# A change to a kernel

A Trainium2 kernel in raw Bass. Each change is traced through the code before it is run; then its result is given, and at the end why.

## The inputs

From the reference program:

~~~python
D_MODEL = 1024
BATCH = 1
SEQ = 1024
DEPTH = 1
DEC_BATCH = 1
DEC_SEQ = 64
PAST_LEN = 512
CHUNK = 64
Q_BLOCK = 128
H_FOX = 8
HD_FOX = 64
D_FOX = H_FOX * HD_FOX
D_CONV = 512
CONV_WIDTH = 31
CONV_STATE = CONV_WIDTH - 1
H_MEM = 4
HD_MEM = 128
D_MEM = H_MEM * HD_MEM
N_MEM = 256
N_BRANCH = 3
PEER_HEADS = 8
PEER_NKEYS = 128
PEER_N = PEER_NKEYS * PEER_NKEYS
PEER_DK = 256
PEER_TOPK = 16
PEER_TOK_BLOCK = 128
EPS = 1e-6
OFF_Q = 0
OFF_K = OFF_Q + D_FOX
OFF_V = OFF_K + D_FOX
OFF_F = OFF_V + D_FOX
OFF_GLU = OFF_F + H_FOX
OFF_MQ = OFF_GLU + 2 * D_CONV
OFF_G = OFF_MQ + D_MEM
IN_COLS = OFF_G + N_BRANCH * D_MODEL
kernel_name = 'fox_conformer_memory_peer_stream_step'
_drawn_inputs = setup_inputs
def setup_inputs(seed: int = 0) -> dict:
    key = jax.random.key(seed)
    ks = iter(jax.random.split(key, 40))
    def nrm(shape, scale):
        return jax.random.normal(next(ks), shape, jnp.float32) * scale
    def gain(shape):
        return 1.0 + nrm(shape, 0.05)
    L = DEPTH
    return {
        'x_prompt': nrm((BATCH, SEQ, D_MODEL), 1.0),
        'x_sample': nrm((DEC_BATCH, DEC_SEQ, D_MODEL), 1.0),
        'mem_prompt': nrm((BATCH, N_MEM, D_MODEL), 1.0),
        'cache_fox_k': nrm((L, DEC_BATCH, PAST_LEN, H_FOX, HD_FOX), 1.0),
        'cache_fox_v': nrm((L, DEC_BATCH, PAST_LEN, H_FOX, HD_FOX), 1.0),
        'cache_fox_logf': jax.nn.log_sigmoid(2.5 + nrm((L, DEC_BATCH, PAST_LEN, H_FOX), 0.5)),
        'cache_conv': nrm((L, DEC_BATCH, CONV_STATE, D_CONV), 0.5),
        'cache_mem_k': nrm((L, DEC_BATCH, N_MEM, H_MEM, HD_MEM), 1.0),
        'cache_mem_v': nrm((L, DEC_BATCH, N_MEM, H_MEM, HD_MEM), 1.0),
        'norm1_w': gain((L, D_MODEL)),
        'w_in': nrm((L, D_MODEL, IN_COLS), D_MODEL ** -0.5),
        'b_forget': 2.5 + nrm((L, H_FOX), 0.5),
        'fox_q_norm': gain((L, HD_FOX)),
        'fox_k_norm': gain((L, HD_FOX)),
        'w_fox_o': nrm((L, D_FOX, D_MODEL), D_FOX ** -0.5),
        'w_dw': nrm((L, CONV_WIDTH, D_CONV), CONV_WIDTH ** -0.5),
        'b_dw': nrm((L, D_CONV), 0.02),
        'conv_ln_w': gain((L, D_CONV)),
        'conv_ln_b': nrm((L, D_CONV), 0.02),
        'w_conv_o': nrm((L, D_CONV, D_MODEL), D_CONV ** -0.5),
        'mem_norm_w': gain((L, D_MODEL)),
        'w_mem_kv': nrm((L, D_MODEL, 2 * D_MEM), D_MODEL ** -0.5),
        'mem_q_norm': gain((L, HD_MEM)),
        'mem_k_norm': gain((L, HD_MEM)),
        'w_mem_o': nrm((L, D_MEM, D_MODEL), D_MEM ** -0.5),
        'w_out': nrm((L, D_MODEL, D_MODEL), D_MODEL ** -0.5),
        'norm2_w': gain((L, D_MODEL)),
        'peer_w_q': nrm((L, D_MODEL, PEER_HEADS * PEER_DK), D_MODEL ** -0.5),
        'peer_keys1': nrm((L, PEER_HEADS, PEER_NKEYS, PEER_DK // 2), (PEER_DK // 2) ** -0.5),
        'peer_keys2': nrm((L, PEER_HEADS, PEER_NKEYS, PEER_DK // 2), (PEER_DK // 2) ** -0.5),
        'peer_u': nrm((L, PEER_N, D_MODEL), D_MODEL ** -0.5),
        'peer_v': nrm((L, PEER_N, D_MODEL), 0.3),
    }
def setup_inputs(seed=0):
    import zlib
    import numpy as np
    out = dict(_drawn_inputs(seed))
    spreads = {}
    factors = {'cache_fox_logf': 21.532,
     'fox_q_norm': 4.113,
     'b_dw': 2.803,
     'conv_ln_b': 4.258,
     'mem_q_norm': 7.335}
    for name, (base, spread) in spreads.items():
        noise = np.random.default_rng([zlib.crc32(name.encode()), seed]).standard_normal(out[name].shape)
        drawn = base * np.exp(spread * noise) if base else spread * noise
        out[name] = __import__('jax').numpy.asarray(drawn.astype(out[name].dtype))
    for name, factor in factors.items():
        out[name] = (out[name] * factor).astype(out[name].dtype)
    return out
~~~

## The kernel

This version passes the check below. Parts that the changes do not touch are left out, as marked.

~~~python
from contextlib import ExitStack
import concourse.bass as bass
from concourse import mybir
F32 = mybir.dt.float32
U32 = mybir.dt.uint32
ALU = mybir.AluOpType
ACT = mybir.ActivationFunctionType
AX = mybir.AxisListType.X
P = 128
D = 1024
KC = D // P
SEQ = 1024
NT = SEQ // P
SAM = 64
SAMPLE = NT
PAST = 512
TOK = SEQ + P
HF, DF = 8, 64
HM, DM = 4, 128
NMEM = 256
DC = 512
CT = DC // P
CW = 31
HIST = CW - 1
NH, NK, TOPK = 8, 128, 16
NSLOT = NH * TOPK
EPS = 1e-6
MASKED = -1e30
LOWEST = -3.4e38
C_GLU = 3 * HF * DF + HF
C_MQ = C_GLU + 2 * DC
C_G = C_MQ + HM * DM
GATES = 3 * D
S0 = 1
BANK = 512
CONV_OUT = SEQ + HIST + SAM
class Tile:
    def __init__(self, u, b, sample=False, last=False):
        self.u, self.b, self.sample, self.last = u, b, sample, last
        self.n = 2 * u + b
# ... lines 41 to 45 left out
def all_tiles(eng, emit):
# ... lines 47 to 50 left out
    end = Tile(NT // 2 - 1, 1)
    end.before_sample = True
# ... lines 53 to 59 left out
class Chain:
    def __init__(self, eng, sem):
        self.eng, self.sem, self.n = eng, sem, 0
        self.taken = 0
    def step(self, ins):
        ins.then_inc(self.sem, 1)
        self.n = self.n + 1
        self.taken += 1
        return ins
# ... lines 69 to 73 left out
class Phase:
    def __init__(self, nc, tag):
        self.nc, self.tag, self.started = nc, tag, []
        self.stack = ExitStack()
# ... lines 78 to 82 left out
    def sb(self, name, shape, dt=F32):
        return self.stack.enter_context(self.nc.sbuf_tensor(f"{self.tag}_{name}", shape, dt))
    def banks(self, name, n):
        return self.stack.enter_context(self.nc.psum_tensor(f"{self.tag}_{name}_ps", [P, n, BANK], F32))
    def sem(self, name, start=S0):
        sem = self.nc.alloc_semaphore(name=f"{self.tag}_{name}")
        if start:
            self.started.append(sem)
        return sem
    def start(self):
        engines = (self.nc.sync, self.nc.gpsimd, self.nc.scalar, self.nc.tensor, self.nc.vector)
        for k, sem in enumerate(self.started):
            engines[k % len(engines)].sem_inc(sem, S0)
        self.nc.all_engine_barrier()
    def sems(self, name, n, start=S0):
        return [self.sem(f"{name}{i}", start) for i in range(n)]
V_NORM1, V_MEMNORM, V_LNW, V_LNB, V_BDW, V_ROWS = 0, 8, 16, 20, 24, 28
def constants(nc, io, scr, c):
    with Phase(nc, "const") as p:
        rows = p.sb("vec_rows", [V_ROWS, P])
# ... lines 103 to 105 left out
        loaded, zeroed, made, turned, kept = (p.sem(n) for n in ("c_loaded", "c_zeroed", "c_made", "c_turned", "c_kept"))
# ... lines 107 to 144 left out
class Chunk:
    def __init__(self, name, kind, bank, src, width, head=0, gain=None, rows_out=None, turn=None, turned_out=None):
        self.name, self.kind, self.bank, self.src, self.width = name, kind, bank, src, width
        self.head, self.gain, self.rows_out, self.turn, self.turned_out = head, gain, rows_out, turn, turned_out
def project(nc, c, tag, x_tile, vec0, weights, chunks, tiles, xT_out=None, forget=None, a_cols=None):
    with Phase(nc, tag) as p:
# ... lines 151 to 153 left out
        at = 0
# ... lines 155 to 167 left out
        rows = {ch.name: p.sb(f"rows_{ch.name}", [P, BANK]) for ch in chunks if ch.kind != "forget"}
        stage = {ch.name: p.sb(f"turned_{ch.name}", [ch.turn, BANK // ch.turn, P]) for ch in turns if ch.turned_out}
        pT, pC, pX, pY = p.banks(f"pT", 2), p.banks(f"pC", 3), p.banks(f"pX", 2), p.banks(f"pY", 1)
        s_w = {ch.name: p.sem(f"w_{ch.name}_in_sbuf") for ch in chunks}
        s_gain, s_zero = p.sem("gains_in_sbuf"), p.sem("x_pad_zeroed")
# ... lines 173 to 178 left out
        s_open = p.sem("turn_opened")
# ... lines 180 to 189 left out
        def before(ch):
            line = x_users if ch.turn == DF else y_users
            k = line.index(ch)
            return (line[k - 1], 0) if k else (line[-1], 1)
# ... lines 194 to 197 left out
        with nc.Block() as block:
# ... lines 199 to 233 left out
            def _(act):
# ... lines 235 to 244 left out
                def keep_xT(T):
# ... lines 246 to 249 left out
                    for k in range(KC):
                        ins = act.activation(xT[T.b][:, k, :], pT[:, k // 4, (k % 4) * P:(k % 4 + 1) * P], ACT.Copy,
                                             scale=c.vec[:, vec0 + k:vec0 + k + 1])
# ... lines 253 to 314 left out
            def _(dve):
# ... lines 316 to 321 left out
                def emit(T):
                    n = T.n
                    if not T.last:
                        N = T.next()
# ... lines 326 to 376 left out
def decay(nc, io, scr, c):
    NC = PAST // P
    with Phase(nc, "decay") as p:
# ... lines 380 to 383 left out
        zeros = p.sb("scan_zeros", [HF, TOK])
# ... lines 385 to 398 left out
        abs_, exp_, log_, done = (p.sem(n) for n in ("d_abs", "d_exp", "d_log", "d_logf"))
# ... lines 400 to 492 left out
def gates_and_conv(nc, io, scr, c):
    NG = GATES // BANK
    with Phase(nc, "gates") as p:
# ... lines 496 to 500 left out
        s_w = p.sems("gate_w_in_sbuf", NG)
# ... lines 502 to 565 left out
class Unit:
    def __init__(self, q_at, rows, k_at, keys, values, masked, out_tile):
        self.q_at, self.rows, self.k_at, self.keys = q_at, rows, k_at, keys
        self.values, self.masked, self.out_tile = values, masked, out_tile
        self.groups = [values[i:i + 4] for i in range(0, len(values), 4)]
def attention(nc, c, tag, heads, K, dh, q_cols, k_cols, v_tiles, units, loads, out):
    scale = float(dh) ** -0.5
# ... lines 573 to 575 left out
    with Phase(nc, tag) as p:
# ... lines 577 to 583 left out
        S = [p.banks(f"scores{b}", 2) for b in range(2)]
        T = p.banks("turned", 2)
# ... lines 586 to 590 left out
        s_open = p.sem("sample_opened")
        n_loads = len(loads(0, 0))
        class At:
            def __init__(self, i, b, m):
                w = b * U + m
                self.b, self.m, self.unit, self.slot, self.before = b, m, units[m], w % 2, U * i + w // 2
                g = b * n_groups + sum(len(u.groups) for u in units[:m])
                self.group = [((g + k) % 2, n_groups * i + (g + k) // 2) for k in range(len(self.unit.groups))]
# ... lines 599 to 607 left out
        with nc.Block() as block:
            @block.tensor
            def _(pe):
# ... lines 611 to 624 left out
                def rest(i, a):
                    u = a.unit
                    pe.wait_ge(s_exp[a.slot], S0 + a.before + 1)
                    for (g, used), tiles in zip(a.group, u.groups):
# ... lines 629 to 631 left out
                        for k, (vt, keys) in enumerate(tiles):
                            at = (vt - u.values[0][0]) * P
# ... lines 634 to 732 left out
def memory_attention(nc, io, scr, c):
# ... lines 734 to 739 left out
    attention(nc, c, "mem", HM, DM, DM, SEQ + SAM, 2 * NMEM, 2 * M, units, lambda h, b: [
        (("qT",), scr["mqT"][h, :, 0:SEQ + SAM]), (("kT", every, slice(0, NMEM)), scr["mkT"][0, h]),
        (("kT", every, slice(NMEM, 2 * NMEM)), scr["mkT"][1, h]),
        (("v", every, slice(0, M)), v_p[h]), (("v", every, slice(M, 2 * M)), v_c[h])], scr["mem"])
def merge(nc, io, scr, c):
    BK = DC // P
    with Phase(nc, "merge") as p:
# ... lines 747 to 753 stand in the diff
        yn = p.sb("y_normed", [P, DC])
        turned = {n: p.sb(f"{n}_T", [P, BK, P]) for n in ("fox", "mem", "conv")}
        m, part = p.sb("merged", [P, D]), p.sb("gated_part", [P, D])
        mT = p.sb("merged_T", [P, KC, P])
        x2, h2, junk = p.sb("x2", [P, D]), p.sb("h2", [P, D]), p.sb("junk", [P, D])
# ... lines 759 to 765 stand in the diff
        s_ln, s_std, s_yn = p.sem("ln_step"), p.sem("ln_root"), p.sem("y_normed")
        s_prod, s_used = p.sem("product"), p.sems("product_read", 2)
        s_gate, s_sq, s_root, s_h, s_h2 = (p.sem(n) for n in ("gate_step", "x2_squares", "x2_root", "h2_step", "h2"))
        s_open = p.sem("opened")
        s_rstd, s_x2a = p.sem("ln_scale"), p.sem("x2_first_half")
        s_x2out, s_h2out = p.sem("x2_stored"), p.sem("h2_stored")
# ... lines 772 to 774 left out
        with nc.Block() as block:
            @block.sync
            def _(sp):
                for buf, src in ((fox, scr["fox"][0]), (mem, scr["mem"][0]), (y, y_view[:, :, 0:P]), (gates, scr["gates"][0]), (x, x_p[0])):
                    sp.dma_start(buf[0][:], src).then_inc(s_in[0], 16)
                for n in ("w_fox_o", "w_mem_o", "w_conv_o"):
# ... lines 781 to 789 stand in the diff
                    sp.wait_ge(s_x2[b], S0 + T.u)
                    sp.dma_start(fox[b][0:n, :], scr["fox"][T.n, 0:n, :]).then_inc(s_in[b], 16)
                    sp.dma_start(mem[b][0:n, :], scr["mem"][T.n, 0:n, :]).then_inc(s_in[b], 16)
                    sp.dma_start(y[b][:, :, 0:n], y_view[:, :, SEQ + HIST:] if T.sample else y_view[:, :, bass.ts(T.n, P)])\
                        .then_inc(s_in[b], 16)
                    sp.dma_start(gates[b][0:n, :], scr["gates"][T.n, 0:n, :]).then_inc(s_in[b], 16)
                    sp.dma_start(x[b][0:n, :], io["x_sample"][0] if T.sample else x_p[T.n]).then_inc(s_in[b], 16)
                def emit(T):
                    n = SAM if T.sample else P
                    if not T.last:
                        load(T.next())
                    sp.wait_ge(s_x2[T.b], S0 + T.u + 1)
# ... lines 802 to 811 stand in the diff
                def turn_branches(T):
                    n, N = (SAM if T.sample else P), T.n
                    pe.wait_ge(s_in[T.b], S0 + 16 * n_in * (T.u + 1))
                    pe.wait_ge(s_yn, S0 + N)
                    for j in range(CT):
                        ins = pe.transpose(pY[0:n, 0, j * P:(j + 1) * P], y[T.b][:, j, 0:n], c.ident[:])
                    ins.then_inc(s_y, 1)
                    for src, bank, kept, done in ((fox, pF, s_fk, s_f), (mem, pM, s_mk, s_m)):
# ... lines 820 to 822 left out
                        ins.then_inc(done, 1)
                def emit(T):
# ... lines 825 to 830 left out
                    if isinstance(T.u, int) or T.b == 0:
                        pe.wait_ge(s_w, S0 + 64)
# ... lines 833 to 857 left out
            def _(act):
# ... lines 859 to 867 left out
                def emit(T):
# ... lines 869 to 871 left out
                    for k in range(BK):
                        ins = act.activation(turned["conv"][:, k, 0:n], pN[:, 0, k * P:k * P + n], ACT.Silu,
                                             scale=c.vec[:, V_LNW + k:V_LNW + k + 1], bias=c.vec[:, V_LNB + k:V_LNB + k + 1])
# ... lines 875 to 890 left out
            def _(dve):
# ... lines 892 to 905 left out
                def emit(T):
# ... lines 907 to 909 left out
                    step = 10 * N
                    for br, (g_at, use) in enumerate(((0, 0), (2, 1), (1, 2))):
                        for h in range(2):
                            cols = slice(h * BANK, (h + 1) * BANK)
                            dst = m if br == 0 else part
# ... lines 915 to 918 left out
                            step = step + 1
                            dve.wait_ge(s_gate, S0 + step)
                            dve.sem_inc(s_used[h], 1)
                            if br:
                                dve.tensor_tensor(m[0:n, cols], m[0:n, cols], part[0:n, cols], ALU.add).then_inc(s_gate, 1)
                                step = step + 1
                                dve.wait_ge(s_gate, S0 + step)
                    if not T.last:
                        norm_y(T.next())
                    dve.wait_ge(s_x2out, S0 + 16 * N)
                    for h in range(2):
                        cols = slice(h * BANK, (h + 1) * BANK)
                        dve.wait_ge(s_prod, S0 + 8 * N + 6 + h + 1)
                        ins = dve.tensor_tensor(x2[0:n, cols], pP[0:n, h, :], x[b][0:n, cols], ALU.add)
                        if h:
                            ins.then_inc(s_x2[b], 1)
                            dve.wait_ge(s_x2[b], S0 + T.u + 1)
# ... lines 936 to 938 left out
                        dve.sem_inc(s_used[h], 1)
                    dve.wait_ge(s_root, S0 + N + 1)
                    dve.reciprocal(inv[0:n, :], root[0:n, :]).then_inc(s_h, 1)
# ... lines 942 to 966 stand in the diff
        qs, qT = p.sb("q", [P, 2 * NK]), p.sb("q_T", [P, 2, P])
        sc, rep = p.sb("side_scores", [P, 2, NK]), p.sb("side_rest", [P, 2, NK])
        top, topi, topf = p.sb("side_top", [P, 2, TOPK]), p.sb("side_idx", [P, 2, TOPK], U32), p.sb("side_idx_f", [P, 2, TOPK])
        cand, crest = p.sb("pairs", [P, TOPK * TOPK]), p.sb("pairs_rest", [P, TOPK * TOPK])
        best, pos = p.sb("best", [P, TOPK]), p.sb("best_pos", [P, TOPK], U32)
        split, splitf = p.sb("pos_split", [P, 2, TOPK], U32), p.sb("pos_split_f", [P, 2, TOPK])
        hot, pick = p.sb("one_hot", [P, 2 * TOPK * TOPK]), p.sb("picked", [P, 2 * TOPK])
        iota = p.sb("iota", [P, TOPK])
# ... lines 975 to 981 stand in the diff
        s_h2n, s_hcopy, s_hturn, s_hT = (p.sem(n) for n in ("h2_in_sbuf", "h2_copied", "h2_turned", "h2T_kept"))
# ... lines 983 to 1006 stand in the diff
            def _(sp):
                for s, name in enumerate(("peer_keys1", "peer_keys2")):
                    sp.dma_start(u[s][:].rearrange("p (h d) -> p h d", h=NH), io[name][0].rearrange("h k d -> k h d")).then_inc(s_keys, 16)
                sp.dma_start(h2n[:], scr["h2"][0]).then_inc(s_h2n, 16)
                for q in range(4):
                    n = NH * 2 * NK // 4
                    sp.dma_start(wq[:, :, q * n:(q + 1) * n], io["peer_w_q"][0, :, q * n:(q + 1) * n].rearrange("(k p) n -> p k n", p=P))\
                      .then_inc(s_w, 16)
                sp.dma_start(x2[:], scr["x2"][0]).then_inc(s_x2, 16)
                with sp.Fori(0, NT) as t:
                    sp.wait_ge(s_hturn, S0 + t + 1)
                    sp.wait_ge(s_hcopy, S0 + t + 1)
                    sp.dma_start(h2n[:], scr["h2"][t + 1]).then_inc(s_h2n, 16)
                    sp.wait_ge(s_init, S0 + t + 1)
                    sp.dma_start(x2[:], scr["x2"][t + 1]).then_inc(s_x2, 16)
                    sp.wait_ge(s_y, S0 + t + 1)
                    sp.dma_start(y_p[t], y[:]).then_inc(s_yout, 16)
                sp.wait_ge(s_y, S0 + NT + 1)
                sp.dma_start(io["y_sample"][0], y[0:SAM, :]).then_inc(s_yout, 16)
                sp.wait_ge(s_yout, S0 + 16 * (NT + 1))
            @block.gpsimd
# ... lines 1028 to 1053 stand in the diff
                    if h == 0:
                        pe.wait_ge(s_keys, S0 + 32)
                    if h >= 2:
                        pe.wait_ge(s_kkeep, S0 + h - 1)
                    for s in range(2):
                        ins = pe.transpose(pH[:, h % 2, s * P:(s + 1) * P], u[s][:, h * P:(h + 1) * P], c.ident[:])
                    ins.then_inc(s_kturn, 1)
# ... lines 1061 to 1112 stand in the diff
                            ins = pe.transpose(pQT[:, 0, s * P:(s + 1) * P], qs[:, s * NK:(s + 1) * NK], c.ident[:])
                        ins.then_inc(s_qt, 1)
                    else:
                        pe.wait_ge(s_qtk, S0 + R + 1)
                        pe.wait_ge(s_done, S0 + R)
                        for s in range(2):
# ... lines 1119 to 1125 stand in the diff
                    act.wait_ge(s_kturn, S0 + h + 1)
# ... lines 1127 to 1139 stand in the diff
                        act.activation(qs[:], pQ[:, 0, 0:2 * NK], ACT.Copy).then_inc(s_qk, 1)
                    elif part == 1:
                        act.wait_ge(s_qt, S0 + R + 1)
                        act.wait_ge(s_sc, S0 + R)
                        act.activation(qT[:], pQT[:, 0, 0:2 * P].rearrange("p (s t) -> p s t", s=2), ACT.Copy).then_inc(s_qtk, 1)
                    else:
# ... lines 1146 to 1187 stand in the diff
                    s.link(dve.tensor_copy(sc[:], pS[:, 0, 0:2 * NK].rearrange("p (s k) -> p s k", s=2)))
                    carry()
                    for i in range(2):
                        s.step(dve.max(top[:, i, 0:8], sc[:, i, :]))
# ... lines 1192 to 1216 left out
                    dve.tensor_scalar(ebias[:], best[:, 0:1], -1.0, None, ALU.mult).then_inc(s_eb, 1)
# ... lines 1218 to 1221 left out
                    s.link(dve.tensor_scalar(split[:, 1, :], pos[:], TOPK - 1, None, ALU.bitwise_and))
                    s.link(dve.tensor_copy(splitf[:], split[:]))
                    flat = splitf[:].rearrange("p s j -> p (s j)")
                    s.link(dve.tensor_tensor(hot[:].rearrange("p (m a) -> p m a", a=TOPK), flat.unsqueeze(2).broadcast_to([P, 2 * TOPK, TOPK]),
                                             iota[:].unsqueeze(1).broadcast_to([P, 2 * TOPK, TOPK]), ALU.is_equal))
# ... lines 1227 to 1270 stand in the diff
        ("mem_k_prompt", (1, 1, NMEM, HM, DM)), ("mem_v_prompt", (1, 1, NMEM, HM, DM)),
        ("fox_k_sample", (1, 1, SAM, HF, DF)), ("fox_v_sample", (1, 1, SAM, HF, DF)), ("fox_logf_sample", (1, 1, SAM, HF)),
        ("conv_sample", (1, 1, HIST, DC)))
class Constants:
    pass
def build(nc, io, phases=99):
    scr = {name: nc.dram_tensor(f"scr_{name}", shape, F32).ap() for name, shape in (
# ... lines 1278 to 1281 left out
    with ExitStack() as stack:
        c = Constants()
        c.ident = stack.enter_context(nc.sbuf_tensor("identity", [P, P], F32))
        c.vec = stack.enter_context(nc.sbuf_tensor("feature_vectors", [P, V_ROWS], F32))
# ... lines 1286 to 1295 left out
def front(nc, io, scr, c, phases):
    with ExitStack() as stack:
# ... lines 1298 to 1301 left out
        rows = lambda name: io[name].rearrange("l b (t p) h d -> (l b t) p (h d)", p=P)
        mem_k, mem_v = rows("mem_k_prompt"), rows("mem_v_prompt")
        mem_x = io["mem_prompt"][0].rearrange("(t p) d -> t p d", p=P)
        project(nc, c, "memkv", lambda T: mem_x[T.n], V_MEMNORM, io["w_mem_kv"][0], [
            Chunk("mk", "norm", 0, 0, HM * DM, head=DM, gain=io["mem_k_norm"][0], rows_out=lambda T: mem_k[T.n],
                  turn=P, turned_out=lambda T: scr["mkT"][0, :, :, bass.ts(T.n, P)].rearrange("h d t -> d h t")),
# ... lines 1308 to 1344 left out
    arrays, io = {}, {}
# ... lines 1346 to 1348 left out
        io[name] = nc.dram_tensor(f"in_{name}", a.shape, _mybir.dt.from_np(a.dtype), kind="ExternalInput").ap()
    for name, shape in OUTS:
        io[name] = nc.dram_tensor(f"out_{name}", shape, F32, kind="ExternalOutput").ap()
# ... lines 1352 to 1354 left out
~~~

## The check

Each version is built for the chip and then run in the instruction-level simulator with its race detector on. The run must end, and the outputs must be finite and agree with the reference within bounds. A version can fail by a data race, a semaphore race, a deadlock, NaN or inf, wrong values, a read of memory that it has not written, or a refusal by the build. The simulator fills memory that was never written with NaN and refuses most reads of bytes that still belong to an earlier tile.

## Change 1, to the kernel above

~~~diff
--- before.py
+++ after.py
@@ -747,7 +747,6 @@
         w = {n: p.sb(n, [P, BK, D]) for n in ("w_fox_o", "w_mem_o", "w_conv_o")}
         w_out = p.sb("w_out", [P, KC, D])
         gain = p.sb("norm2_gain", [P, D])
-        zeros = p.sb("zeros", [P - SAM, D])
         fox, mem, y, gates, x = ([p.sb(f"{n}{b}", shape) for b in range(2)] for n, shape in (
             ("fox", [P, DC]), ("mem", [P, DC]), ("y", [P, CT, P]), ("gates", [P, GATES]), ("x", [P, D])))
         stats, mv, std, rstd = p.sb("ln_stats", [P, 6]), p.sb("ln_mean_var", [P, 2]), p.sb("ln_std", [P, 1]), p.sb("ln_scale", [P, 1])
@@ -759,7 +758,7 @@
         ss, root, inv = p.sb("x2_sum", [P, 1]), p.sb("x2_root", [P, 1]), p.sb("x2_scale", [P, 1])
         pY, pF, pM, pN = (p.banks(n, 1) for n in ("y_rows", "fox_T", "mem_T", "yn_T"))
         pP, pX = p.banks("products", 2), p.banks("merged_T", 2)
-        s_w, s_gain, s_zero, s_zout = (p.sem(n) for n in ("w_in_sbuf", "gain_in_sbuf", "zeroed", "zeros_stored"))
+        s_w, s_gain = p.sem("w_in_sbuf"), p.sem("gain_in_sbuf")
         s_in, s_x2 = p.sems("tile_in_sbuf", 2), p.sems("x2_done", 2)
         s_y, s_f, s_m, s_ynT, s_mT = (p.sem(n) for n in ("y_turned", "fox_turned", "mem_turned", "yn_turned", "merged_turned"))
         s_fk, s_mk, s_silu, s_mk2 = (p.sem(n) for n in ("foxT_kept", "memT_kept", "silu", "mergedT_kept"))
@@ -781,9 +780,6 @@
                     sp.dma_start(w[n][:], io[n][0].rearrange("(k p) n -> p k n", p=P)).then_inc(s_w, 16)
                 sp.dma_start(w_out[:], io["w_out"][0].rearrange("(k p) n -> p k n", p=P)).then_inc(s_w, 16)
                 sp.dma_start(gain[:], io["norm2_w"][0].partition_broadcast(P)).then_inc(s_gain, 16)
-                sp.wait_ge(s_zero, S0 + 1)
-                for n in ("x2", "h2"):
-                    sp.dma_start(scr[n][SAMPLE, SAM:P, :], zeros[:]).then_inc(s_zout, 16)
                 def load(T):
                     n = SAM if T.sample else P
                     b = T.b
@@ -802,10 +798,12 @@
                     sp.dma_start(scr["x2"][T.n, 0:n, :], x2[0:n, :]).then_inc(s_x2out, 16)
                     sp.wait_ge(s_h2, S0 + T.n + 1)
                     sp.dma_start(scr["h2"][T.n, 0:n, :], h2[0:n, :]).then_inc(s_h2out, 16)
+                    if T.sample:
+                        sp.dma_start(scr["x2"][T.n, n:P, :], x2[0:n, :]).then_inc(s_x2out, 16)
+                        sp.dma_start(scr["h2"][T.n, n:P, :], h2[0:n, :]).then_inc(s_h2out, 16)
                 all_tiles(sp, emit)
-                sp.wait_ge(s_x2out, S0 + 16 * (NT + 1))
-                sp.wait_ge(s_h2out, S0 + 16 * (NT + 1))
-                sp.wait_ge(s_zout, S0 + 32)
+                sp.wait_ge(s_x2out, S0 + 16 * (NT + 2))
+                sp.wait_ge(s_h2out, S0 + 16 * (NT + 2))
             n_in = 5
             @block.tensor
             def _(pe):
@@ -942,25 +940,42 @@
                     dve.wait_ge(s_h, S0 + N + 1)
                     dve.wait_ge(s_h2out, S0 + 16 * N)
                     dve.scalar_tensor_tensor(h2[0:n, :], x2[0:n, :], inv[0:n, 0:1], gain[0:n, :], ALU.mult, ALU.mult).then_inc(s_h2, 1)
-                dve.memset(zeros[:], 0.0).then_inc(s_zero, 1)
                 dve.wait_ge(s_gain, S0 + 16)
                 norm_y(Tile(0, 0))
                 all_tiles(dve, emit)
-RING = 8
+U_RING, V_RING = 8, 16
 ROUND = 2 * TOPK
 GROUP = 4
-GROUPS = ROUND // GROUP
+TURNS = NH // 2
+class Turn:
+    def __init__(self, t, hp):
+        self.sample = t is SAMPLE
+        self.steps = TOPK // 2 if self.sample else TOPK
+        self.number = TURNS * t + hp
+        if self.sample:
+            self.before = ROUND * TURNS * NT + 2 * self.steps * hp
+            self.u_uses = ROUND // U_RING * TURNS * NT + 2 * self.steps // U_RING * hp
+            self.v_uses = ROUND // V_RING * TURNS * NT + 2 * self.steps // V_RING * hp
+            self.groups = ROUND // GROUP * TURNS * NT + 2 * self.steps // GROUP * hp
+        else:
+            B = self.number
+            self.before, self.groups = ROUND * B, ROUND // GROUP * B
+            self.u_uses, self.v_uses = ROUND // U_RING * B, ROUND // V_RING * B
+        self.out = SAM if self.sample else P
+    def former(self, q):
+        return ROUND + self.before - 2 * self.steps + self.steps * (q + 1)
 def experts(nc, io, scr, c):
     with Phase(nc, "peer") as p:
         wq = p.sb("w_q", [P, KC, NH * 2 * NK])
         keysT = p.sb("keys_T", [P, 2 * NH, NK])
-        u = [p.sb(f"u_rows{k}", [P, D]) for k in range(RING)]
-        v = [p.sb(f"v_rows{k}", [P, D]) for k in range(RING)]
+        u = [p.sb(f"u_rows{k}", [P, D]) for k in range(U_RING)]
+        v = [p.sb(f"v_rows{k}", [P, D]) for k in range(V_RING)]
         h2n, h2 = p.sb("h2_next", [P, D]), p.sb("h2", [P, D])
         h2T = p.sb("h2_next_T", [P, KC, P])
         x2, y = p.sb("x2", [P, D]), p.sb("y", [P, D])
-        idx = p.sb("expert_idx", [P, NSLOT], U32)
-        g = p.sb("expert_gate", [P, NSLOT])
+        idx = p.sb("expert_idx", [P, 2, TOPK], U32)
+        g = p.sb("expert_gate", [P, 2, TOPK])
+        twins = p.sb("twin_identity", [P, SAM])
         idx_slot = [p.sb(f"idx_slot{q}", [P, TOPK], U32) for q in range(2)]
         g_slot, dots, gl, wt = ([p.sb(f"{n}{q}", [P, TOPK]) for q in range(2)] for n in ("gate_slot", "dots", "gelu", "weights"))
         diag = [p.sb(f"diag{k}", [P, P]) for k in range(GROUP)]
@@ -975,7 +990,7 @@
         ebias, ex, esum, einv = p.sb("exp_bias", [P, 1]), p.sb("exps", [P, TOPK]), p.sb("exp_sum", [P, 1]), p.sb("exp_scale", [P, 1])
         acc, pQ, pQT, pS, pH = p.banks("acc", 2), p.banks("q", 1), p.banks("q_T", 1), p.banks("scores", 1), p.banks("h2_T", 2)
         s_w, s_keys, s_kturn, s_kkeep, s_iota = (p.sem(n) for n in ("wq_in_sbuf", "keys_in_sbuf", "keys_turned", "keysT_kept", "iota"))
-        s_u, s_v = p.sems("u_gathered", RING, start=0), p.sems("v_gathered", RING, start=0)
+        s_u, s_v = p.sems("u_gathered", U_RING, start=0), p.sems("v_gathered", V_RING, start=0)
         s_dot, s_sum, s_diag = p.sem("dots"), p.sem("sums"), p.sem("diagonals")
         s_gelu, s_wt = p.sem("gelu"), p.sem("weights")
         s_islot, s_gslot = p.sem("idx_copied"), p.sem("gate_copied")
@@ -983,24 +998,40 @@
         s_x2, s_init, s_y, s_yout = (p.sem(n) for n in ("x2_in_sbuf", "sum_started", "y_rows", "y_stored"))
         s_q, s_qk, s_qt, s_qtk, s_sc = (p.sem(n) for n in ("q", "q_kept", "q_turned", "qT_kept", "side_scores"))
         s_route, s_eb, s_ex, s_done = (p.sem(n) for n in ("route_step", "exp_bias", "exps", "routed"))
-        s_open = p.sem("opened")
+        s_twins = p.sem("twins")
         s_carry = p.sem("wait_carried")
         s_pcarry = p.sem("pool_wait_carried")
+        ROUTE_AT = (0, 4, 6)
         ROUTE = 26
         y_p = io["y_prompt"][0].rearrange("(t p) d -> t p d", p=P)
-        def tiles(eng, before, turn, after=lambda t: None, route0=None):
-            before(None, 0)
-            with eng.Fori(0, NH // 2) as hp:
-                turn(None, 0, hp, P)
+        def tiles(eng, start, queries, turn, end):
+            queries(0)
+            turn(None, 0, 0)
             with eng.Fori(0, NT) as t:
-                before(t, t + 1)
-                with eng.Fori(0, NH // 2) as hp:
-                    turn(t, t + 1, hp, P)
-                after(t)
-            before(SAMPLE, None)
-            with eng.Fori(0, NH // 2) as hp:
-                turn(SAMPLE, None, hp, SAM)
-            after(SAMPLE)
+                start(t)
+                with eng.Fori(0, TURNS - 1) as hp:
+                    T = Turn(t, hp)
+                    turn(T, 2 * T.number + 2, 2 * hp + 2)
+                queries(t + 1)
+                T = Turn(t, TURNS - 1)
+                turn(T, 2 * T.number + 2, 0)
+                end(t)
+            start(SAMPLE)
+            with eng.Fori(0, TURNS - 1) as hp:
+                T = Turn(SAMPLE, hp)
+                turn(T, 2 * T.number + 2, 2 * hp + 2)
+            turn(Turn(SAMPLE, TURNS - 1), None, None)
+            end(SAMPLE)
+        nothing = lambda t: None
+        def picked(dst, src, T, copy, sem):
+            if not T.sample:
+                copy(dst, src).then_inc(sem, 1)
+            else:
+                n = T.steps
+                copy(dst[0:SAM, 0:n], src[0:SAM, 0:n]).then_inc(sem, 1)
+                copy(dst[SAM:P, 0:n], src[SAM:P, n:2 * n]).then_inc(sem, 1)
+        def copied(T, q):
+            return 2 * T.number + q + 1 if not T.sample else 2 * TURNS * NT + 2 * (2 * (T.number - TURNS * NT) + q + 1)
         p.start()
         with nc.Block() as block:
             @block.sync
@@ -1028,26 +1059,26 @@
             def _(pool):
                 pool.iota(iota[:], pattern=[[1, TOPK]], base=0, channel_multiplier=0,
                           allow_small_or_imprecise_dtypes=True).then_inc(s_iota, 1)
-                def turn(t, r, hp, rows):
-                    if t is None:
+                def turn(T, R, head):
+                    if T is None:
                         return
-                    B = t * (NH // 2) + hp
                     for q in range(2):
-                        pool.wait_ge(s_done, S0 + NH * t + 2 * hp + q + 1)
-                        pool.wait_ge(s_dot, S0 + ROUND * B + TOPK * (q + 1))
-                        pool.wait_ge(s_sum, S0 + ROUND * B + TOPK * (q + 1))
-                        pool.tensor_copy(idx_slot[q][:], idx[:, bass.ts(2 * hp + q, TOPK)]).then_inc(s_islot, 1)
-                        pool.wait_ge(s_islot, S0 + 2 * B + q + 1)
-                        for j in range(TOPK):
-                            k = j % RING
-                            at = TOPK * q + j
+                        pool.wait_ge(s_done, S0 + 2 * T.number + q + 1)
+                        pool.wait_ge(s_dot, S0 + T.former(q))
+                        pool.wait_ge(s_sum, S0 + T.former(q))
+                        pool.sem_inc(s_pcarry, 1)
+                        picked(idx_slot[q][:], idx[:, q, :], T, pool.tensor_copy, s_islot)
+                        pool.wait_ge(s_islot, S0 + copied(T, q))
+                        for j in range(T.steps):
+                            at = T.steps * q + j
                             for rows_of, table, ring, used in ((u, "peer_u", s_u, s_dot), (v, "peer_v", s_v, s_sum)):
-                                pool.wait_ge(used, S0 + ROUND * B + ROUND + at - RING + 1)
+                                k = at % len(ring)
+                                pool.wait_ge(used, S0 + ROUND + T.before + at - len(ring) + 1)
                                 pool.sem_inc(s_pcarry, 1)
-                                pool.indirect_dma_start(rows_of[k][0:rows, :], None, io[table][0],
-                                                        bass.IndirectOffsetOnAxis(ap=idx_slot[q][0:rows, j:j + 1], axis=0)).then_inc(ring[k], 16)
+                                pool.indirect_dma_start(rows_of[k][:], None, io[table][0],
+                                                        bass.IndirectOffsetOnAxis(ap=idx_slot[q][:, j:j + 1], axis=0)).then_inc(ring[k], 16)
                 pool.wait_ge(s_kturn, S0 + NH)
-                tiles(pool, lambda t, r: None, turn)
+                tiles(pool, nothing, nothing, turn, nothing)
             @block.tensor
             def _(pe):
                 for h in range(NH):
@@ -1061,52 +1092,29 @@
                 pe.wait_ge(s_kkeep, S0 + NH)
                 pe.wait_ge(s_w, S0 + 64)
                 pe.sem_inc(s_sum, ROUND)
-                def before(t, r):
-                    rows = P if r is not None else SAM
-                    if t is not None:
-                        pe.wait_ge(s_x2, S0 + 16 * (t + 1))
-                        pe.wait_ge(s_y, S0 + t)
-                        for h in range(2):
-                            ins = pe.matmul(acc[0:rows, h, :], c.ident[:, 0:rows], x2[:, h * BANK:(h + 1) * BANK],
-                                            start=True, stop=True)
-                        ins.then_inc(s_init, 1)
-                    if r is not None:
-                        pe.wait_ge(s_h2n, S0 + 16 * (r + 1))
-                        pe.wait_ge(s_hT, S0 + r)
+                def start(t):
+                    rows = SAM if t is SAMPLE else P
+                    pe.wait_ge(s_x2, S0 + 16 * (t + 1))
+                    pe.wait_ge(s_y, S0 + t)
+                    for h in range(2):
+                        ins = pe.matmul(acc[0:rows, h, :], c.ident[:, 0:rows], x2[:, h * BANK:(h + 1) * BANK],
+                                        start=True, stop=True)
+                    ins.then_inc(s_init, 1)
+                def queries(t):
+                    pe.wait_ge(s_h2n, S0 + 16 * (t + 1))
+                    pe.wait_ge(s_hT, S0 + t)
+                    for k in range(KC):
+                        ins = pe.transpose(pH[:, k // 4, (k % 4) * P:(k % 4 + 1) * P], h2n[:, k * P:(k + 1) * P], c.ident[:])
+                    ins.then_inc(s_hturn, 1)
+                    pe.wait_ge(s_hT, S0 + t + 1)
+                def route(R, head, part):
+                    if part == 0:
+                        pe.wait_ge(s_qk, S0 + R)
                         for k in range(KC):
-                            ins = pe.transpose(pH[:, k // 4, (k % 4) * P:(k % 4 + 1) * P], h2n[:, k * P:(k + 1) * P], c.ident[:])
-                        ins.then_inc(s_hturn, 1)
-                def turn(t, r, hp, rows):
-                    for q in range(2):
-                        head = 2 * hp + q
-                        if r is not None:
-                            R = NH * r + head
-                            pe.wait_ge(s_hT, S0 + r + 1)
-                            pe.wait_ge(s_qk, S0 + R)
-                            for k in range(KC):
-                                ins = pe.matmul(pQ[:, 0, 0:2 * NK], h2T[:, k, :], wq[:, k, bass.ts(head, 2 * NK)],
-                                                start=(k == 0), stop=(k == KC - 1))
-                            ins.then_inc(s_q, 1)
-                        if t is None:
-                            route(r, q, head, 0)
-                            route(r, q, head, 1)
-                            continue
-                        B = t * (NH // 2) + hp
-                        for j in range(TOPK):
-                            at = TOPK * q + j
-                            if r is not None and j in (5, 9):
-                                route(r, q, head, j // 9)
-                            pe.wait_ge(s_diag, S0 + ROUND + ROUND * B + at + 1)
-                            pe.wait_ge(s_v[j % RING], 16 * (ROUND // RING * B + 2 * q + j // RING + 1))
-                            if rows < P:
-                                pe.sem_inc(s_open, 1)
-                            for h in range(2):
-                                ins = pe.matmul(acc[0:rows, h, :], diag[j % GROUP][0:rows, 0:rows], v[j % RING][0:rows, h * BANK:(h + 1) * BANK],
-                                                start=False, stop=False, skip_group_check=True)
-                            ins.then_inc(s_sum, 1)
-                def route(r, q, head, part):
-                    R = NH * r + head
-                    if part == 0:
+                            ins = pe.matmul(pQ[:, 0, 0:2 * NK], h2T[:, k, :], wq[:, k, bass.ts(head, 2 * NK)],
+                                            start=(k == 0), stop=(k == KC - 1))
+                        ins.then_inc(s_q, 1)
+                    elif part == 1:
                         pe.wait_ge(s_qk, S0 + R + 1)
                         pe.wait_ge(s_qtk, S0 + R)
                         for s in range(2):
@@ -1119,7 +1127,23 @@
                             ins = pe.matmul(pS[:, 0, s * NK:(s + 1) * NK], qT[:, s, :],
                                             keysT[:, bass.ds(2 * head + s, 1), :].rearrange("p o k -> p (o k)"), start=True, stop=True)
                         ins.then_inc(s_sc, 1)
-                tiles(pe, before, turn)
+                def turn(T, R, head):
+                    for q in range(2):
+                        if T is None:
+                            for part in range(3):
+                                route(R + q, head + q, part)
+                            continue
+                        for j in range(T.steps):
+                            at = T.steps * q + j
+                            if R is not None and j in ROUTE_AT:
+                                route(R + q, head + q, ROUTE_AT.index(j))
+                            pe.wait_ge(s_diag, S0 + ROUND + T.before + at + 1)
+                            pe.wait_ge(s_v[at % V_RING], 16 * (T.v_uses + at // V_RING + 1))
+                            for h in range(2):
+                                ins = pe.matmul(acc[0:T.out, h, :], diag[at % GROUP][:, 0:T.out], v[at % V_RING][:, h * BANK:(h + 1) * BANK],
+                                                start=False, stop=False, skip_group_check=True)
+                            ins.then_inc(s_sum, 1)
+                tiles(pe, start, queries, turn, nothing)
             @block.scalar
             def _(act):
                 for h in range(NH):
@@ -1127,13 +1151,12 @@
                     act.activation(keysT[:, 2 * h:2 * h + 2, :], pH[:, h % 2, 0:2 * P].rearrange("p (s k) -> p s k", s=2), ACT.Copy)\
                        .then_inc(s_kkeep, 1)
                 act.sem_inc(s_diag, ROUND)
-                def before(t, r):
-                    if r is not None:
-                        act.wait_ge(s_hturn, S0 + r + 1)
-                        act.wait_ge(s_q, S0 + NH * r)
-                        act.activation(h2T[:], pH[:].rearrange("p a (k t) -> p (a k) t", t=P), ACT.Copy).then_inc(s_hT, 1)
-                def route(r, head, part):
-                    R = NH * r + head
+                act.wait_ge(s_twins, S0 + 1)
+                def queries(t):
+                    act.wait_ge(s_hturn, S0 + t + 1)
+                    act.wait_ge(s_q, S0 + NH * t)
+                    act.activation(h2T[:], pH[:].rearrange("p a (k t) -> p (a k) t", t=P), ACT.Copy).then_inc(s_hT, 1)
+                def route(R, part):
                     if part == 0:
                         act.wait_ge(s_q, S0 + R + 1)
                         act.wait_ge(s_qt, S0 + R)
@@ -1146,42 +1169,48 @@
                         act.wait_ge(s_eb, S0 + R + 1)
                         act.wait_ge(s_done, S0 + R)
                         act.activation(ex[:], best[:], ACT.Exp, bias=ebias[:, 0:1], accum_out=esum[:]).then_inc(s_ex, 1)
-                def turn(t, r, hp, rows):
+                def turn(T, R, head):
                     for q in range(2):
-                        head = 2 * hp + q
-                        for k in range(TOPK // GROUP):
-                            if t is not None:
-                                B = t * (NH // 2) + hp
-                                at = TOPK * q + GROUP * k
-                                cols = slice(GROUP * k, GROUP * (k + 1))
-                                act.wait_ge(s_dot, S0 + ROUND + ROUND * B + at + GROUP)
-                                act.activation(gl[q][0:rows, cols], dots[q][0:rows, cols], ACT.Gelu).then_inc(s_gelu, 1)
-                                act.wait_ge(s_wt, S0 + GROUPS * B + TOPK // GROUP * q + k + 1)
-                                for j in range(GROUP):
-                                    act.wait_ge(s_sum, S0 + ROUND + ROUND * B + at + j - GROUP + 1)
-                                    act.activation(diag[j][0:rows, 0:rows], c.ident[0:rows, 0:rows], ACT.Copy,
-                                                   scale=wt[q][0:rows, GROUP * k + j:GROUP * k + j + 1]).then_inc(s_diag, 1)
-                            if r is not None and k < 2:
-                                route(r, head, k)
-                        if r is not None:
-                            route(r, head, 2)
-                tiles(act, before, turn)
+                        if T is None:
+                            for part in range(3):
+                                route(R + q, part)
+                            continue
+                        for k in range(T.steps // GROUP):
+                            at = T.steps * q + GROUP * k
+                            cols = slice(GROUP * k, GROUP * (k + 1))
+                            act.wait_ge(s_dot, S0 + ROUND + T.before + at + GROUP)
+                            act.activation(gl[q][:, cols], dots[q][:, cols], ACT.Gelu).then_inc(s_gelu, 1)
+                            act.wait_ge(s_wt, S0 + T.groups + T.steps // GROUP * q + k + 1)
+                            for j in range(GROUP):
+                                act.wait_ge(s_sum, S0 + ROUND + T.before + at + j - GROUP + 1)
+                                eye = twins[:] if T.sample else c.ident[:]
+                                act.activation(diag[j][:, 0:T.out], eye, ACT.Copy,
+                                               scale=wt[q][:, GROUP * k + j:GROUP * k + j + 1]).then_inc(s_diag, 1)
+                            if R is not None and k < 2:
+                                route(R + q, k)
+                        if R is not None:
+                            route(R + q, 2)
+                def end(t):
+                    rows = SAM if t is SAMPLE else P
+                    done = ROUND * TURNS * (t + 1) if t is not SAMPLE else ROUND * TURNS * NT + TOPK * TURNS
+                    act.wait_ge(s_sum, S0 + ROUND + done)
+                    act.wait_ge(s_yout, S0 + 16 * t)
+                    act.activation(y[0:rows, :], acc[0:rows, :, :].rearrange("p a n -> p (a n)"), ACT.Copy).then_inc(s_y, 1)
+                tiles(act, nothing, queries, turn, end)
             @block.vector
             def _(dve):
                 dve.sem_inc(s_dot, ROUND)
                 dve.wait_ge(s_iota, S0 + 1)
-                def before(t, r):
-                    if t is not None:
-                        rows = P if r is not None else SAM
-                        dve.wait_ge(s_dot, S0 + ROUND + ROUND * (NH // 2) * t)
-                        dve.wait_ge(s_h2n, S0 + 16 * (t + 1))
-                        dve.tensor_copy(h2[:], h2n[:]).then_inc(s_hcopy, 1)
-                        dve.wait_ge(s_hcopy, S0 + t + 1)
-                        carry()
+                dve.tensor_tensor(twins[:], c.ident[:, 0:SAM], c.ident[:, SAM:P], ALU.add).then_inc(s_twins, 1)
+                def start(t):
+                    dve.wait_ge(s_dot, S0 + ROUND + ROUND * TURNS * t)
+                    dve.wait_ge(s_h2n, S0 + 16 * (t + 1))
+                    dve.tensor_copy(h2[:], h2n[:]).then_inc(s_hcopy, 1)
+                    dve.wait_ge(s_hcopy, S0 + t + 1)
+                    carry()
                 def carry():
                     dve.sem_inc(s_carry, 1)
-                def route(r, head):
-                    R = NH * r + head
+                def route(R, q, former):
                     s = Chain(dve, s_route)
                     s.n = ROUTE * R
                     dve.wait_ge(s_sc, S0 + R + 1)
@@ -1227,44 +1256,36 @@
                     hot4 = hot[:].rearrange("p (s j a) -> p s j a", s=2, a=TOPK)
                     s.link(dve.tensor_tensor(hot4, hot4, topf[:].unsqueeze(2).broadcast_to([P, 2, TOPK, TOPK]), ALU.mult))
                     s.link(dve.tensor_reduce(pick[:], hot[:].rearrange("p (m a) -> p m a", a=TOPK), AX, ALU.add))
-                    if not (isinstance(r, int) and r == 0):
-                        dve.wait_ge(s_islot, S0 + NH * (r - 1) + head + 1)
-                    s.step(dve.scalar_tensor_tensor(idx[:, bass.ts(head, TOPK)], pick[:, 0:TOPK], float(NK), pick[:, TOPK:], ALU.mult, ALU.add))
+                    if former is not None:
+                        dve.wait_ge(s_islot, S0 + copied(former, q))
+                        dve.wait_ge(s_gslot, S0 + copied(former, q))
+                    s.step(dve.scalar_tensor_tensor(idx[:, q, :], pick[:, 0:TOPK], float(NK), pick[:, TOPK:], ALU.mult, ALU.add))
                     dve.wait_ge(s_ex, S0 + R + 1)
                     s.link(dve.reciprocal(einv[:], esum[:]))
-                    dve.tensor_scalar(g[:, bass.ts(head, TOPK)], ex[:], einv[:, 0:1], None, ALU.mult).then_inc(s_done, 1)
+                    dve.tensor_scalar(g[:, q, :], ex[:], einv[:, 0:1], None, ALU.mult).then_inc(s_done, 1)
                     assert s.taken == ROUTE, s.taken
-                def turn(t, r, hp, rows):
+                def turn(T, R, head):
                     for q in range(2):
-                        head = 2 * hp + q
-                        if t is not None:
-                            B = t * (NH // 2) + hp
-                            dve.wait_ge(s_done, S0 + NH * t + head + 1)
-                            dve.wait_ge(s_wt, S0 + GROUPS * B)
-                            dve.tensor_copy(g_slot[q][:], g[:, bass.ts(head, TOPK)]).then_inc(s_gslot, 1)
-                            dve.wait_ge(s_diag, S0 + ROUND * B + TOPK * (q + 1))
-                            for j in range(TOPK):
-                                k = j % RING
-                                at = TOPK * q + j
-                                dve.wait_ge(s_u[k], 16 * (ROUND // RING * B + 2 * q + j // RING + 1))
-                                dve.tensor_tensor_reduce(u[k][0:rows, :], u[k][0:rows, :], h2[0:rows, :], 1.0, 0.0, ALU.mult, ALU.add,
-                                                         dots[q][0:rows, j:j + 1]).then_inc(s_dot, 1)
+                        if T is not None:
+                            dve.wait_ge(s_done, S0 + 2 * T.number + q + 1)
+                            picked(g_slot[q][:], g[:, q, :], T, dve.tensor_copy, s_gslot)
+                            dve.wait_ge(s_diag, S0 + T.former(q))
+                            for j in range(T.steps):
+                                at = T.steps * q + j
+                                k = at % U_RING
+                                dve.wait_ge(s_u[k], 16 * (T.u_uses + at // U_RING + 1))
+                                dve.tensor_tensor_reduce(u[k][:], u[k][:], h2[:], 1.0, 0.0, ALU.mult, ALU.add,
+                                                         dots[q][:, j:j + 1]).then_inc(s_dot, 1)
                                 if j % GROUP == GROUP - 1:
                                     n = j // GROUP
                                     cols = slice(GROUP * n, GROUP * (n + 1))
-                                    dve.wait_ge(s_gelu, S0 + GROUPS * B + TOPK // GROUP * q + n + 1)
+                                    dve.wait_ge(s_gelu, S0 + T.groups + T.steps // GROUP * q + n + 1)
                                     if n == 0:
-                                        dve.wait_ge(s_gslot, S0 + 2 * B + q + 1)
-                                    dve.tensor_tensor(wt[q][0:rows, cols], gl[q][0:rows, cols], g_slot[q][0:rows, cols], ALU.mult)\
-                                       .then_inc(s_wt, 1)
-                        if r is not None:
-                            route(r, head)
-                def after(t):
-                    rows = P if t is not SAMPLE else SAM
-                    dve.wait_ge(s_sum, S0 + ROUND + ROUND * (NH // 2) * (t + 1))
-                    dve.wait_ge(s_yout, S0 + 16 * t)
-                    dve.tensor_copy(y[0:rows, :], acc[0:rows, :, :].rearrange("p a n -> p (a n)")).then_inc(s_y, 1)
-                tiles(dve, before, turn, after)
+                                        dve.wait_ge(s_gslot, S0 + copied(T, q))
+                                    dve.tensor_tensor(wt[q][:, cols], gl[q][:, cols], g_slot[q][:, cols], ALU.mult).then_inc(s_wt, 1)
+                        if R is not None:
+                            route(R + q, q, T)
+                tiles(dve, start, nothing, turn, nothing)
 OUTS = (("y_prompt", (1, SEQ, D)), ("y_sample", (1, SAM, D)),
         ("fox_k_prompt", (1, 1, SEQ, HF, DF)), ("fox_v_prompt", (1, 1, SEQ, HF, DF)), ("fox_logf_prompt", (1, 1, SEQ, HF)),
         ("conv_prompt", (1, 1, HIST, DC)),
~~~

### Trace

1. The hunks, in order.
- Merge: `zeros`, `s_zero`, `s_zout` and the memset go. The sample tile's `x2[0:n]` and `h2[0:n]` are stored a second time into scratch rows `n:P`, and the final waits become `16 * (NT + 2)`.
- `U_RING` 8, `V_RING` 16, class `Turn`; the sample has 8 steps on 128 partitions.
- `v` grows to 16 tiles; `idx` and `g` shrink to `[P, 2, TOPK]`; `twins` and `s_twins` are new; `s_open` goes.
- `tiles`: routing runs one turn ahead instead of one tile; `picked`, `copied`.
- Pool, PE, ACT and DVE turns are rewritten; the `acc` to `y` copy moves to ACT; DVE drops `dve.wait_ge(s_wt, S0 + GROUPS * B)`.

2. Merge. The extra stores follow the `s_x2` and `s_h2` waits and write disjoint DRAM rows. Each semaphore gets 9 + 1 DMAs, and 16·(8+2) = 160 matches. All 128 rows of sample scratch are written before `experts` reads them.

3. SBUF per partition in `experts`, in bytes: `wq` 65536, `keysT` 8192, `u` 32768, `v` 65536, `h2n`/`h2`/`h2T`/`x2`/`y` 20480, `diag` 2048, `qs`/`qT`/`sc`/`rep`/`cand`/`crest` 6144, `hot` 2048, `ident` 512, `vec` 112, small tiles about 2300. The total is near 205,700 (201 KiB). The Trainium skill, "SBUF — State Buffer", leaves about 208 KiB usable, so about 7 KiB is spare. Constants in lines 1286 to 1295 are left out.

4. Counts. Turns are numbered 0..35, the sample being 32..35. Routes: R = 0, 1 first, then turn n routes 2n+2+q, ending at 71; turn 35 routes nothing. Turn n waits `s_done` ≥ 2n+q+1, which route 2n+q gives.
Sample: `before` = 1024+16hp, `u_uses` = 128+2hp, `v_uses` = 64+hp, `groups` = 256+4hp. These fit 16 steps, with each u slot used twice and each v slot once. `copied`: prompt 2n+q+1, sample 64+2(2hp+q+1), two copies each. ACT `end`: 128(t+1), and sample 1024+64 = 1088.

5. Is `former` right at the seam? Prompt: `before`+16(q+1), which after the ROUND preload means half q of the previous turn is finished. Sample hp=0: 32+1024−16+8(q+1) = 1048 and 1056. The last prompt turn's q=0 half ends at 32+1008 = 1040 and its q=1 half at 1056, so both are covered, and both are reached by turn 31. Sample hp=1: 1064 and 1072, the ends of hp=0's halves.

6. Deadlock between routing and steps? PE at j=0 issues the q matmul, needing `s_qk` ≥ R from the previous half. At j=4 it waits `s_qk` R+1: ACT gives it after group k=0, whose diagonals wait `s_sum` only for steps of the previous half. At j=6 it waits `s_qtk` R+1: ACT gives it after group k=1, whose diagonal j waits `s_sum` ≥ 32+before+at+j−3 with at=4, meaning PE steps 0..3, already issued. Steps 4 and 5 need diagonals of k=1, written before that.
PE also waits `s_done` ≥ R, from the DVE route at the end of the previous half. That route needs ACT part 2, after ACT's last group, which needs only `s_dot`, `s_wt` and PE steps up to 11. Pool's u gather at step `at` waits for dot at−8 and the v gather for sum at−16. With the sample's 8 steps, j = 0, 4, 6 and k = 0, 1 all exist, so no cycle forms.

7. `queries(t+1)`. PE waits `s_h2n` ≥ 16(t+2). SP issues that load after `s_hturn` t+1 and `s_hcopy` t+1 (DVE `start(t)`). The next load waits for `s_hturn` t+2 and `s_hcopy` t+2, so `h2n` holds tile t+1 for both readers. ACT waits `s_q` ≥ 8(t+1): the third turn of tile t routes up to R = 8t+7, a count of 8t+8. PE's trailing `s_hT` wait guards the new `h2T`. SP's order (h2n, x2, y) blocks nothing, since the `s_y` wait comes last.

8. `idx[:, q]` and `g[:, q]`. Route R+q in turn T overwrites half q after `s_islot` and `s_gslot` reach `copied(T, q)`, the copies of the same turn. The readers wait `s_done`; the `idx` write precedes a `s.link` before that increment, as before. Pool's write of `idx_slot[q]` waits `s_dot` and `s_sum` at `former(q)`, whose producers waited on the gather semaphores.

9. Does dropping the `s_wt` wait leave `g_slot[q]` unordered? The earlier reader is `tensor_tensor(wt[q], gl[q], g_slot[q])` on DVE in turn n−1, and the copy comes before the `s_diag` wait. Same-engine order alone is not relied on. After those products DVE runs route 2n+q, whose chained steps DVE waits on, and then the `s_done` ≥ 2n+q+1 wait. That route also waits `s_ex` R+1, from ACT part 2, issued after ACT waited `s_wt` ≥ groups+…+k+1 for the last group of half q. So product → `s_wt` → ACT → `s_ex` → DVE → `s_done` is an explicit chain. Every turn 0..34 routes, so the chain exists for turns 1..35, and turn 0 has no earlier reader.

10. `dots`, `wt`, `gl`. DVE waits `s_diag` ≥ `former(q)` before rewriting `dots[q]` and `wt[q]`; those diagonals follow the gelu reads on ACT through `s_wt`. ACT rewrites `gl[q]` after having waited `s_wt` for the earlier product. `diag[j]` is rewritten after `s_sum` for step at+j−4.

11. `acc` on ACT. It reads after `s_sum` covers the tile and `s_yout` ≥ 16t frees `y`. PE's `start(t)` waits `s_y` ≥ t before the `start=True` matmul. The other PSUM tensors sit in other banks. For the sample, `start=True` covers partitions 0..63 and the accumulating matmuls write those same partitions, as `diag[..][:, 0:64]` gives 64 outputs from K=128.

12. Sample values. Rows 64..127 duplicate rows 0..63, so both halves route alike. `picked` gives the lower rows slots 0..7 and the upper rows slots 8..15, in columns 0..7; source and destination start at partition 64 together. `twins[p, m]` is 1 at p=m and p=m+64, so out[m] sums both experts. Both of its inputs start at partition 0, `ident` comes from the constants phase, and ACT waits `s_twins`. Only columns 0..7 of the slots are read.

13. Build shape. The old code carried `pe.sem_inc(s_open, 1)` for the sample after two waits with register values; it is removed, while Pool gains an `s_pcarry` increment after three waits. The PE prompt path always had the same two waits before a matmul. What these increments guard against in the builder is not printed, and the Trainium skill does not say. Semaphores grow by 8.

14. Weighing. No step reaches a fault. The riskiest new access is the `g_slot[q]` copy without its old wait, closed by `dve.wait_ge(s_ex, S0 + R + 1)` and `dve.wait_ge(s_done, S0 + 2 * T.number + q + 1)`. Remaining risk lies in the SBUF margin and the removed `s_open`. The forecast is a pass.

Verdict before the run: it passes the check (chance of passing: 66 in 100).

### Result

The version failed with a data race.

~~~text
RaceCondition: Serialization hazard (Pool instruction with Q7 core 4 reading SBUF partitions 64-79 then Pool instruction with Q7 core 0 reading SBUF partitions 64-79): the earlier instruction completes at semaphore $105 >= 2048 and engine Pool has only waited for $105 >= 2032 when the current instruction issues; two Q7 cores both reading, or both writing, the same 16 SBUF partitions at the same time can corrupt data and hang the Pool engine (seen on trn2 hardware). Make the Pool engine wait for the earlier instruction's completion before it issues the current one.
Earlier instruction:
I-7283 :  PL DMACopy out=[dt.float32@peer_u_rows0_set:[[1024, 128], [1, 1024]]] in=[dt.float32@in_peer_u_set:[[1024, 16384], [1, 1024]], dt.uint32@peer_idx_slot1_set+8:[[16, 128], [1, 1]], R[Pool_last_index_7281]] queue=qPoolDynamic mode=Copy oob_is_err=True cce_op=AluOpType.bypass single_packet=False ant_dge_precooked=False  update:S[peer_u_gathered0]+=16
Current instruction:
I-7395 :  PL TensorCopy out=[dt.uint32@peer_idx_slot0_set+1024:[[16, 64], [1, 8]]] in=[dt.uint32@peer_expert_idx_set+2056:[[32, 64], [1, 8]]]  update:S[peer_idx_copied]++1
~~~

## Trying a fix

The message pairs a gather with a copy. `idx_slot1` +8 in `peer_u_rows0` is step 24 of prompt turn 31, completing `u_gathered0` at 4·32·16 = 2048. `expert_idx` +2056 is row 64, column 8: the second copy in `picked` for the sample's q=0. Cores count from the operand's start partition, so that copy puts core 0 on partitions 64-79, where the gather had core 4. Pool has waited `s_dot` only to `T.former(0)` = 1048, 1016 real steps, ending at step 23. Slot 0 was last used there at step 16, hence 2032. The added line `copy(dst[SAM:P, 0:n], ...)` sets this off; q=1 and later turns repeat it, and v gathers lag too. Before each sample copy, both counts must cover every issued gather: `ROUND + T.before + T.steps * q`. Only Pool needs this, so `former` stays unchanged for DVE.

~~~diff
--- before.py
+++ after.py
@@ -1065,6 +1065,7 @@
                     for q in range(2):
                         pool.wait_ge(s_done, S0 + 2 * T.number + q + 1)
-                        pool.wait_ge(s_dot, S0 + T.former(q))
-                        pool.wait_ge(s_sum, S0 + T.former(q))
+                        settled = ROUND + T.before + T.steps * q if T.sample else T.former(q)
+                        pool.wait_ge(s_dot, S0 + settled)
+                        pool.wait_ge(s_sum, S0 + settled)
                         pool.sem_inc(s_pcarry, 1)
                         picked(idx_slot[q][:], idx[:, q, :], T, pool.tensor_copy, s_islot)
~~~

At the seam both waits become 1056, all 1024 prompt steps, so slot 0's 2048 is covered, as are the v gathers; later halves wait for 1064, 1072 and so on. Those steps need only gathers already issued, and no route they depend on needs the next index copy, so no cycle forms. The existing `s_islot` wait holds the following gathers behind the upper copy. No space or semaphore is added. The remaining risk is a second fault in the sample turns that this one hid. Chance of passing: 84 in 100.

The patched version passed the check.

The run confirms that the longer Pool waits remove the reported overlap and reveal no second fault; the patched version was not run on a chip. It cures the fault, since each upper copy now follows every earlier gather. "Before each sample copy, both counts must cover every issued gather" is too wide: only the copy starting at partition 64 needs the longer wait, and it needs only the completion of the earlier gathers, not the dots and sums that use their rows. The lower copy is held too, and the sample's gathers no longer overlap the previous half's unfinished steps.

## Why change 1 failed

The message's rule decides the case: two Q7 cores must not both read, or both write, the same 16 partitions at once, and a wait by Pool for the earlier instruction's completion separates them. Before the change, `pool.tensor_copy(idx_slot[q][:], ...)` spanned all 128 partitions and the gathers started at partition 0, so each core kept its own rows and needed no such wait.

The message reports corruption and hangs on trn2; this kernel on a chip is not run.

The trace in hindsight. Step 12 passed the faulty copy with "source and destination start at partition 64 together". It checked values and start partitions, and did not ask what a start at 64 means on Pool, where the cores are counted from it. `picked(idx_slot[q][:], idx[:, q, :], T, pool.tensor_copy, s_islot)` shows the engine, and its Pool neighbours were never listed.

Step 5 counted the wait correctly and step 8 relied on it, but "both are covered" holds only for earlier readers of the same `idx_slot[q]`. The gathers of the other half read indices on all 128 partitions and were not considered.

Step 14 therefore ranked the wrong access as riskiest. The patched version passed with only the Pool waits raised, so the other changed counts needed no repair for this check.

To carry over. When a change gives a Pool instruction an operand that starts at a partition other than 0, list the Pool instructions before and after it, indirect gathers included, that no Pool wait for the earlier one's completion separates from it. Look for 16-partition groups that a different core serves in the two instructions, both reading or both writing, even where the tiles differ.
